# A change to a kernel

A Trainium2 kernel in raw Bass. Each change is traced through the code before it is run; then its result is given, and at the end why.

## The inputs

From the reference program:

~~~python
D_MODEL = 1024
BATCH = 1
SEQ = 512
DEPTH = 1
MLA_HEADS = 4
QK_NOPE_DIM = 64
QK_ROPE_DIM = 32
V_HEAD_DIM = 64
Q_RANK = D_MODEL // 4
KV_RANK = D_MODEL // 8
ROPE_BASE = 10000.0
Q_BLOCK = 128
SG_GROUPS = 4
SG_WIDTH = D_MODEL // 4
SG_CHUNK = 128
CONV_WIDTH = D_MODEL // 4
CONV_K = 3
POOL_WINDOWS = (2, 4, 8, 16)
POOL_WIDTH = D_MODEL // 4
POOL_GROUP = POOL_WIDTH // 4
N_BRANCH = 4
D_FF = 4 * D_MODEL
EPS = 1e-6
N_IN = Q_RANK + KV_RANK + QK_ROPE_DIM + 2 * SG_WIDTH + 3 * CONV_WIDTH + POOL_WIDTH + N_BRANCH * D_MODEL
_first_inputs = first_inputs
_narrow_inputs = first_inputs
N_HEADS_ATTN = 8
HEAD_DIM_ATTN = 64
V_DIM_ATTN = 2 * HEAD_DIM_ATTN
ATTN_WIDTH = N_HEADS_ATTN * V_DIM_ATTN
SSM_WIDTH = D_MODEL
SSM_HEADDIM = 64
N_HEADS_SSM = SSM_WIDTH // SSM_HEADDIM
SSM_GROUPS = 4
SSM_HEADS_PER_GROUP = N_HEADS_SSM // SSM_GROUPS
SSM_STATE = 128
CONV_WIDTH_2 = 5
CONV_CH = SSM_WIDTH + 2 * SSM_GROUPS * SSM_STATE
CHUNK = 128
D_MIX = ATTN_WIDTH + SSM_WIDTH
def setup_inputs(seed=0):
    out = dict(first_inputs(seed))
    for name, value in second_inputs(seed + 1).items():
        if name != "x":
            out[name + "_2"] = value
    for name, value in third_inputs(seed + 2).items():
        if name != "x":
            out[name + "_3"] = value
    return out
def setup_inputs(seed=0):
    import zlib
    import numpy as np
    out = dict(_drawn_inputs(seed))
    spreads = {}
    factors = {'cmp_pe_v_3': 4.774, 'ln1_g_3': 2.701, 'moe_b_group_3': 7.665}
    for name, (base, spread) in spreads.items():
        noise = np.random.default_rng([zlib.crc32(name.encode()), seed]).standard_normal(out[name].shape)
        drawn = base * np.exp(spread * noise) if base else spread * noise
        out[name] = __import__('jax').numpy.asarray(drawn.astype(out[name].dtype))
    for name, factor in factors.items():
        out[name] = (out[name] * factor).astype(out[name].dtype)
    return out
~~~

## The kernel

This version passes the check below. Parts that the changes do not touch are left out, as marked.

~~~python
import math
from contextlib import ExitStack
import numpy as np
import concourse.bass as bass
from concourse import mybir
F32 = mybir.dt.float32
I32 = mybir.dt.int32
U32 = mybir.dt.uint32
ALU = mybir.AluOpType
ACT = mybir.ActivationFunctionType
AX = mybir.AxisListType
P = 128
S = 512
D = 1024
NT = S // P
# ... lines 16 to 21 left out
        self.sem, self.base, self.sent = sem, 0, 0
    def up(self, by=1):
        self.sent += by
        return by
    def at(self, n):
        return self.base + n
class Core:
# ... lines 29 to 32 left out
        self.banks = [ctx.enter_context(nc.psum_tensor(f"bank{i}", [P, 512], F32)) for i in range(8)]
        self.chunks = []
        self.at = {}
# ... lines 36 to 41 left out
    def sig(self, name):
        if name not in self.signals:
            self.signals[name] = Signal(self.ctx.enter_context(self.nc.semaphore(name)))
        s = self.signals[name]
        s.base = s.sent
        return s
    def region(self, unit, off, *shape):
        n = int(np.prod(shape))
        v = self.arena[:, int(unit * UNIT) + off:int(unit * UNIT) + off + n]
        if len(shape) == 2:
            v = v.rearrange("p (a b) -> p a b", a=shape[0])
        if len(shape) == 3:
            v = v.rearrange("p (a b c) -> p a b c", a=shape[0], b=shape[1])
        return v
    def plan(self, key, *parts):
        self.at[key] = len(self.chunks)
# ... lines 58 to 81 left out
        count = 16 * sum(len(self.chunks[m][1]) for m in range(n % RING, n + 1, RING))
# ... lines 83 to 117 left out
        def _(dve):
            if before_v:
                before_v(dve, own["v"])
            emptier(dve, "v")
            if after_v:
                after_v(dve, own["v"])
        @block.scalar
        def _(act):
            if before_a:
                before_a(act, own["a"])
            emptier(act, "a")
# ... lines 129 to 131 left out
        def _(sync):
            c.load_weights(sync)
# ... lines 134 to 140 left out
def turns(c, sources):
    def run(pe, bank):
        at = 0
        for s in sources:
            q, m = s.shape
            last = pe.transpose(bank[0:m, at:at + q], s, c.ident[0:q, 0:q])
            at += q
        return last
    return run
# ... lines 150 to 166 left out
    squared, mean, root, done = (c.sig(x) for x in ("squares_summed", "mean_ready", "root_ready", "inverse_ready"))
    n = len(sources)
    width = sources[0].shape[1]
    with c.nc.Block() as block:
        @block.scalar
        def _(act):
            for i, s in enumerate(sources):
                act.activation(junk[:, 0:s.shape[1]], s, ACT.Square, accum_out=out[:,
                        i:i + 1]).then_inc(squared.sem, squared.up())
                act.wait_ge(squared.sem, squared.sent)
            act.wait_ge(mean.sem, mean.at(n))
            act.activation(out[:, 0:n], out[:, 0:n], ACT.Sqrt).then_inc(root.sem, root.up())
        @block.vector
        def _(dve):
            dve.wait_ge(squared.sem, squared.at(n))
            for i, s in enumerate(sources):
                dve.tensor_scalar(out[:, i:i + 1], out[:, i:i + 1], 1.0 / s.shape[1], eps, ALU.mult,
                                  ALU.add).then_inc(mean.sem, mean.up())
            dve.wait_ge(root.sem, root.at(1))
            dve.reciprocal(out[:, 0:n], out[:, 0:n]).then_inc(done.sem, done.up())
        @block.sync
        def _(sync):
            c.load_weights(sync)
def to_features(c, source, dst, gain=None, width=D):
# ... lines 191 to 201 left out
ATT_WORK = 5 * 512 + 16
TURN_LAG, MIX_LAG = 4, 5
def attention(c, units, work):
    probs = work[:, 0:1536].rearrange("p (a b) -> p a b", a=3)
    turned = work[:, 1536:2560].rearrange("p (a b) -> p a b", a=2)
    high, total = work[:, 2560:2568], work[:, 2568:2576]
    high_of, total_of = lambda u: high[:, u % 8:u % 8 + 1], lambda u: total[:, u % 8:u % 8 + 1]
    scores, peak, exps, flipped, copied, mixed, finished = (c.sig(n) for n in (
        "scores_ready", "peak_ready", "probs_ready", "probs_turned", "turned_copied", "mixed_ready", "output_written"))
    masked, highest, inverted = c.sig("mask_added"), c.sig("maximum_ready"), c.sig("inverse_ready")
    factor_ready = {}
    N = len(units)
    def tiles(keys):
        return [(k, min(P, keys - k)) for k in range(0, keys, P)]
# ... lines 216 to 228 left out
                    for k, m in tiles(units[w]["keys"]):
# ... lines 230 to 236 left out
                    ks, vs = tiles(units[w]["keys"]), units[w]["values"]
# ... lines 238 to 253 left out
                    dve.tensor_scalar(high_of(u - 1), high_of(u - 1), -units[u - 1]["scale"], None,
                                      ALU.mult).then_inc(peak.sem, peak.up())
# ... lines 256 to 262 left out
                    dve.tensor_reduce(high_of(u), bank[:, 0:units[u]["keys"]], AX.X,
                                      ALU.max).then_inc(highest.sem, highest.up())
# ... lines 265 to 286 left out
                    n = len(tiles(units[w]["keys"])) * P
# ... lines 288 to 297 left out
        def _(sync):
            c.load_weights(sync)
def products_by_tile(c, pe, keys, hidden, tail, filled, ready, turned, source, follow=None, first_turned=(), freed=(),
                     route=None, last_input=None):
    total, k0 = hidden.shape[1], 0
# ... lines 303 to 309 left out
        signal, count = ready(i)
# ... lines 311 to 351 left out
def down_and_layer_norm(c, keys, hidden, gain_row, bias_row, rows, eps, tail=1,
                        meanwhile=None, follow=None, route=None):
    x, xT = c.x, c.xT
    stats, mv, sd, shift = layer_norm_numbers(c)
    gain, bias = rows[:, 0, :], rows[:, 1, :]
    filled, got, var, root, scaled, centred, gained, normed, turned, emptied = (c.sig(n) for n in (
        "bank_filled", "rows_loaded_scalar", "variance_ready", "root_ready", "scale_ready", "rows_centred",
        "gain_applied", "normed", "rows_turned", "bank_emptied_by_scalar"))
# ... lines 360 to 365 left out
        def _(pe):
            products_by_tile(c, pe, keys, hidden, tail, filled, ready, turned, lambda i: x[:, i, :], follow,
                             ((emptied, 4),), ((emptied_v, 1), (emptied, 5)),
                             lambda i: route.pe(pe, i, emptied_v, emptied) if route else None)
            if route:
                route.count_products(pe)
# ... lines 372 to 415 left out
        def _(pool):
            if meanwhile:
                meanwhile(pool)
            pool.wait_ge(got.sem, got.at(32))
            for i in range(NT - 1):
                pool.wait_ge(gained.sem, gained.at(i + 1))
                pool.tensor_tensor(x[:, i, :], x[:, i, :], bias, ALU.add).then_inc(normed.sem, normed.up())
# ... lines 423 to 450 left out
        def _(sync):
            c.load_weights(sync)
            if route:
                route.transfers(sync)
def copy_to_view(eng, dst, src):
    if hasattr(eng, "activation"):
        return eng.activation(dst, src, ACT.Copy)
    return eng.tensor_copy(dst, src)
def down_and_rms_norm(c, keys, hidden, gain_row, rows, eps, next_gain=None, tail=1, follow=None, opening=None):
# ... lines 460 to 462 left out
    gain, work, junk = rows[:, 0, :], rows[:, 1, :], rows[:, 2, :]
    filled, got, squared, mean, root, added, squared2, scale, normed, turned, emptied = (c.sig(n) for n in (
        "bank_filled", "rows_loaded_scalar", "squares_summed", "mean_ready", "root_ready", "term_added",
        "new_squares_summed", "scale_ready", "normed", "rows_turned", "bank_emptied_by_scalar"))
# ... lines 467 to 473 left out
        def _(pe):
            products_by_tile(c, pe, keys, hidden, tail, filled, lambda i: (ready, ready.at(i + 1)), turned, source,
                             follow, ((emptied_v, 4),) if again else ((emptied_v, 2), (emptied, 2)),
                             ((emptied_v, 6),) if again else ((emptied_v, 3), (emptied, 3)),
                             last_input=opening[1] if opening else None)
# ... lines 479 to 554 left out
        def _(sync):
            c.load_weights(sync)
HEADS, NOPE, ROPE, VDIM, QR, KVR = 4, 64, 32, 64, 256, 128
# ... lines 558 to 585 left out
def tokens_from(c, key, xT, cols, dsts, empties=None, who=None, last=True):
# ... lines 587 to 605 left out
    def __init__(self, c, steps, xT, combos, sums, parts, n_parts=4, follows=False):
# ... lines 607 to 617 left out
        self.product, self.summed, self.combined, self.first_copied, self.fifth_copied = (c.sig(tag + n) for n in (
            "product_done", "weights_summed", "activations_summed", "first_product_copied", "fifth_product_copied"))
# ... lines 620 to 622 left out
        self.weighed, self.between, self.held, self.leaves, self.left_at = None, None, None, False, None
        self.order, self.opened, self.finished = (c.sig(tag + n) for n in ("vector_order", "gates_open",
                                                                           "scalar_order"))
# ... lines 626 to 632 left out
        at = self.AHEAD.index((n, number)) if self.follows and n < 2 else 7 * n + self.ORDER.index(number)
# ... lines 634 to 712 left out
    def start(self, dve, turned=()):
# ... lines 714 to 716 left out
        for signal, count in turned:
# ... lines 718 to 729 left out
        first, (fifth, both, three) = self.first_of(n), self.parts[1:4]
# ... lines 731 to 785 left out
        _, _, kind, dsts = self.steps[-1]
# ... lines 787 to 848 left out
    def __init__(self, c, steps, xT, combos, sums, parts, n_parts=4, tables=None, asides=None):
# ... lines 850 to 852 left out
        for signal, count in turned:
# ... lines 854 to 858 left out
        for signal, count in freed:
# ... lines 860 to 885 left out
        total = hidden.shape[1]
# ... lines 887 to 893 left out
        self.product, self.summed, self.combined, self.first_copied, self.fifth_copied = (c.sig(n) for n in (
            "product_done", "weights_summed", "activations_summed", "first_product_copied", "fifth_product_copied"))
# ... lines 896 to 940 left out
        product, summed, combined = self.product, self.summed, self.combined
# ... lines 942 to 961 left out
        first, fifth, both, three = self.parts
# ... lines 963 to 1013 left out
    def tiles(self, pe, filled, used, ready, turned, source, copied, follow, route=None):
# ... lines 1015 to 1064 left out
def sevens_and_layer_norm(c, name, hidden, gain_row, bias_row, rows, made, eps, follow, before=None,
                          sums=(5, 0), rest=((5, 3072), (5, 3584), (9, 2048), (9, 2560)), route=None,
                          closing=None):
    x, xT = c.x, c.xT
    stats, mv, sd, shift = layer_norm_numbers(c)
    gain, bias = rows[:, 0, :], rows[:, 1, :]
    filled, got, var, root, scaled, centred, gained, normed, turned, emptied = (c.sig(n) for n in (
        "bank_filled", "rows_loaded_scalar", "variance_ready", "root_ready", "scale_ready", "rows_centred",
        "gain_applied", "normed", "rows_turned", "bank_emptied_by_scalar"))
# ... lines 1074 to 1081 left out
        def _(pe):
            for n in range(len(sevens.steps)):
                if before and n == 1:
                    before.wait_for_copies(pe)
                sevens.pe(pe, n, (lambda j: before.pe(pe, j)) if before and n == 0 else None)
            sevens.tiles(pe, filled, used, ready, turned, lambda i: x[:, i, :],
                         lambda i: ((emptied_v, i + 1), (emptied, i + 1)) if route else ((emptied, 2 * i + 2),), follow,
                         (lambda i: route.pe(pe, i, emptied_v, emptied)) if route else None)
            if route:
                route.count_products(pe)
# ... lines 1092 to 1163 left out
        def _(pool):
            if route:
                route.prepare(pool)
            pool.wait_ge(got.sem, got.at(32))
            for i in range(NT - 1):
                pool.wait_ge(gained.sem, gained.at(i + 1))
                pool.tensor_tensor(x[:, i, :], x[:, i, :], bias, ALU.add).then_inc(normed.sem, normed.up())
# ... lines 1171 to 1201 left out
        def _(sync):
            c.load_weights(sync)
            if route:
                route.transfers(sync)
# ... lines 1206 to 1218 left out
        def _(pe):
            for n in range(len(sevens.steps)):
                sevens.pe(pe, n)
            sevens.tiles(pe, filled, used, lambda i: (added, added.at(i + 1)), turned, lambda i: x[:, i, :],
                         lambda i: ((emptied_v, i + 1), (emptied, i + 1)), follow)
# ... lines 1224 to 1271 left out
            def _(pool):
                pool.wait_ge(added.sem, added.at(NT))
                follow.tables(pool)
# ... lines 1275 to 1300 left out
        def _(sync):
            c.load_weights(sync)
# ... lines 1303 to 1356 left out
        def _(sync):
            for i in range(NT):
                sync.dma_start(c.x[:, i, :], a["x"][0, i * P:(i + 1) * P, :]).then_inc(x_loaded[i].sem, x_loaded[i].up(16))
            sync.wait_ge(made.sem, made.at(3))
            for dst, src in moves[0::2]:
                sync.dma_start(dst, src).then_inc(loaded.sem, loaded.up(16))
            c.load_weights(sync)
# ... lines 1364 to 1523 left out
        def _(dve):
            sevens.start(dve)
            sevens.dve(dve, 0)
            sevens.dve(dve, 1)
            dve.wait_ge(sevens.c11_done.sem, sevens.c11_done.at(2))
            dve.wait_ge(sevens.c21_done.sem, sevens.c21_done.at(2))
            convolve_and_pool(c, dve, convpool, branches, count, inverted, order)
            sevens.dve(dve, 2)
# ... lines 1532 to 1551 left out
        def _(pool):
            tables(pool)
        @block.sync
        def _(sync):
            c.load_weights(sync)
# ... lines 1557 to 1592 left out
        def _(act):
            for n in range(len(pairs)):
                if n:
                    sevens.weighed = (weighed, weighed.at(4 * n))
                sevens.act(act, n)
# ... lines 1598 to 1622 left out
        def _(sync):
            branch_weights(sync)
            c.load_weights(sync)
# ... lines 1626 to 1806 left out
def latent_attention(c, branches):
    E = NOPE + ROPE
# ... lines 1809 to 1866 left out
AH, AHD, AVD = 8, 64, 128
# ... lines 1868 to 1981 left out
        def _(pool):
            for h in range(AH):
                if h >= 4:
                    pool.wait_ge(lowest.sem, lowest.at(2 * NT * (h - 3)))
                pool.tensor_scalar(biased[h % 4], dist, -slopes[h] / scale, None,
                                   ALU.mult).then_inc(biases.sem, biases.up())
# ... lines 1988 to 2071 left out
        def _(sync):
            c.load_weights(sync)
# ... lines 2074 to 2098 left out
        def _(pe):
            for i in range(NT):
                if aside:
                    aside(pe, i)
                pe.wait_ge(normed.sem, normed.at(i + 1))
                for h, (k, m) in enumerate(halves):
                    for j in range(m):
                        last = pe.transpose(c.banks[(i * H + h) % 8][:, j * P:(j + 1) * P],
                                            y[:, i, (k + j) * P:(k + j + 1) * P], c.ident[:, :])
                    last.then_inc(turned.sem, turned.up())
# ... lines 2109 to 2112 left out
            def _(pool):
                for i in range(NT):
                    pool.tensor_tensor(y[:, i, :], y[:, i, :], before[:, i, :], ALU.mult).then_inc(multiplied.sem,
                                                                                                   multiplied.up())
# ... lines 2117 to 2190 left out
        def _(sync):
            c.load_weights(sync)
# ... lines 2193 to 2326 left out
def state_space(c, a, mixT, heads):
# ... lines 2328 to 2525 left out
        def _(pool):
            tables(pool)
        @block.sync
        def _(sync):
            c.load_weights(sync)
# ... lines 2531 to 2560 left out
    E = c.region(11, 1024, 4, 512)
# ... lines 2562 to 2592 left out
    def decay_group(n, i, g):
# ... lines 2594 to 2603 left out
        def empty(act, bank, order):
            for r in range(4):
                last = act.activation(e[:, r * P:(r + 1) * P], bank[:, r * P:(r + 1) * P], ACT.Exp,
                                      bias=base[:, i, 4 * g + r:4 * g + r + 1])
# ... lines 2608 to 2645 left out
    def add_carried(dve, n):
        i, g = n // SG, n % SG
        lo, hi = min(i, NT - 1 - i), max(i, NT - 1 - i)
        scaled = c.signals["bank_emptied_by_scalar"]
        dve.wait_ge(skipped.sem, skipped.at(hi + 1))
        dve.wait_ge(scaled.sem, scaled.at(by_scalar["carried", n]))
        o = y[:, lo:hi + 1:hi - lo, g * 256:(g + 1) * 256]
        return dve.tensor_tensor(o, o, tmp[:, n % 2, :].rearrange("p (t e) -> p t e", t=2), ALU.add)
    def carried_group(n, i, g):
        tiles = ((0, i), (1, NT - 1 - i)) if i < NT - 1 - i else ((1, NT - 1 - i), (0, i))
# ... lines 2656 to 2660 left out
        def empty(act, bank, order):
            added = c.signals["bank_emptied_by_vector"]
            if n - 2 >= SG:
                act.wait_ge(added.sem, added.at(by_vector["y", (n - 2) // SG, (n - 2) % SG]))
            for k, (d, tile) in enumerate(tiles):
                for r in range(4):
                    h, lo = 4 * g + r, k * 256 + r * SHD
                    last = act.activation(tmp[:, n % 2, lo:lo + SHD], bank[:, lo:lo + SHD], ACT.Copy,
                                          scale=grow[:, d, tile, h:h + 1])
# ... lines 2670 to 2688 left out
NH, NHD, NG = 8, 64, 2
NCMP, CSTRIDE, CBLOCK = 31, 16, 32
HH, SUB = 4, 32
NSUB = S // SUB
XH, XD, MEM = 4, 256, 256
EPS3 = 1e-6
# ... lines 2695 to 2713 left out
class Memory:
    def __init__(self, c, mem):
        self.c, self.mem = c, mem
# ... lines 2717 to 2738 stand in the diff
        w, bank = self.c.weights(pe, key)[0], self.c.banks[banks[j % 4 // 2]]
        first = j % 2 == 0 or (half is not None and j == 3)
# ... lines 2741 to 2764 left out
def third_mixers(c, a, down2_hidden, down2_left):
    nc, xT = c.nc, c.xT
    qT = c.region(5, 0, 4, S)
    kS, kW = c.region(5, 2048, NG, S), c.region(5, 3072, NG, S)
    kC, vC = c.region(6, 0, NG, S), c.region(6, 1024, NG, S)
    vS, vW = c.region(6, 2048, NT, 128), c.region(6, 2560, NT, 128)
    gates = c.region(6, 3072, NT, 24)
    hq, hk = c.region(7, 0, HH, S), c.region(7, 2048, HH, S)
    hf, hv = c.region(8, 0, HH, S), c.region(8, 2048, NT, 512)
    hgate = c.region(9, 0, NT, 512)
    lb, one_less = c.lower_bound, c.one_less
    mixT = c.region(10, 0, 8, S)
# ... lines 2777 to 2802 left out
    def values_and_gates(i):
        def run(act, bank, order):
            act.activation(vW[:, i, :], bank[:, 0:P], ACT.Copy).then_inc(order.sem, order.up())
# ... lines 2806 to 2811 left out
    mem = c.spare.rearrange("p (i d) -> p i d", i=2)
    def second_weights(pool):
        for n, k in enumerate(("cmp_w2_k_3", "cmp_w2_v_3")):
            pool.dma_start(w2[n], a[k][0].rearrange("(k p) n -> p k n", p=P)).then_inc(got.sem, got.up(16))
        pool.dma_start(mem, a["mem_3"][0].rearrange("(i p) d -> p i d", p=P)).then_inc(got.sem, got.up(16))
        gated.full_masks(pool)
        pool.wait_ge(got.sem, got.at(48))
    blocks = compressed_blocks(c)
    gated = GatedStart(c, hq, hk, hf, lb, one_less)
    place_added = c.sig("term_added")
    def add_places(dve, order):
        dve.wait_ge(c.signals["bank_emptied_by_vector"].sem, c.signals["bank_emptied_by_vector"].at(2))
        for n, (src, pe_name) in enumerate(((kC, "cmp_pe_k_3"), (vC, "cmp_pe_v_3"))):
            for g in range(NG):
                for m in range(2):
                    half = slice(m * 8, m * 8 + 8)
                    tokens = src[:, g, m * CSTRIDE:m * CSTRIDE + NCMP * CSTRIDE].rearrange(
                        "p (n k two) -> p k n two", k=8, two=2)[:, :, :, 0]
                    dst = blocks[n][:, half, g * NCMP:(g + 1) * NCMP]
                    dve.tensor_tensor(dst, tokens, c.col[pe_name][:, half].unsqueeze(2).to_broadcast([P, 8, NCMP]),
                                      ALU.add).then_inc(place_added.sem, place_added.up())
        dve.wait_ge(place_added.sem, place_added.at(8))
# ... lines 2834 to 2875 stand in the diff
                    if t >= 2:
                        pe.wait_ge(lowest.sem, lowest.at(2 * (t - 2) + 2))
                    for a in range(2):
# ... lines 2879 to 2916 stand in the diff
                    hidden = masks[1][:, S - n:S] if b else masks[0][:, i, :]
                    for a in range(2):
                        dve.wait_ge(scores.sem, scores.at(2 * t + a + 1))
                        if t >= 2:
                            dve.wait_ge(exps.sem, exps.at(2 * (t - 2) + a + 1))
                        dve.tensor_tensor_reduce(
# ... lines 2923 to 2955 stand in the diff
                    j, i, b = units[t]
# ... lines 2957 to 2970 stand in the diff
def compressed_blocks(c):
    return [c.region(10, n * 1024, CBLOCK // 2, NG * NCMP) for n in range(2)]
def sparse_attention(c, a, w2, blocks, qT, kS, kW, vS, vW, gates, mixT, memory, gated):
    nc = c.nc
    kcmp = c.region(6, 3168, NG, NCMP)
    vcmp = c.region(6, 3232, NG, NHD)
    hidden = [c.region(6, 3360, 2, NG * NCMP), c.region(6, 3490, 2, NG * NCMP)]
    width = NG * NCMP
    rows = [slice(64 * n, 64 * n + width) for n in range(2)]
    by_block = c.region(10, 2048, 256)
    keys = ("cmp_w1_k_3", "cmp_w1_v_3")
# ... lines 2982 to 3011 left out
    hide, causal = c.region(11, ATT_WORK, NT, NCMP), c.region(11, 2048, S)
    seen = c.small[:, 112:113]
    made = c.sig("iota_made")
    def masks_and_gates(pool):
        pool.memset(seen, 1.0).then_inc(made.sem, made.up())
        pool.memset(hide, 0.0).then_inc(made.sem, made.up())
        pool.memset(causal[:, 0:S - P], 0.0).then_inc(made.sem, made.up())
        pool.tensor_copy(causal[:, S - P:S], c.keep_le[:, :]).then_inc(made.sem, made.up())
# ... lines 3020 to 3022 left out
        pool.affine_select(out=hide, in_=hide, compare_op=ALU.is_ge, fill=NEG, base=-(CBLOCK - 1),
                           pattern=[[P, NT], [-CSTRIDE, NCMP]], channel_multiplier=1).then_inc(made.sem, made.up())
        pool.wait_ge(made.sem, made.at(6))
# ... lines 3026 to 3035 stand in the diff
    def __init__(self, c, hq, hk, hf, lb, one_less):
        self.c, self.hq, self.hk, self.hf, self.lb, self.one_less = c, hq, hk, hf, lb, one_less
        self.q_first = c.region(1, 2048, HH, S)
        self.full, self.masks = c.region(11, 3200, 6, P), c.region(1, 768, 6, 32)
        self.blocks = c.region(11, 0, NT * HH, P)
    def full_masks(self, pool):
# ... lines 3042 to 3061 left out
        pool.tensor_copy(full[:, 0, :], self.c.ident[:, :]).then_inc(made.sem, made.up())
        pool.wait_ge(made.sem, made.sent)
    def keys(self, act, order):
        act.activation(self.c.small[:, 97:98], self.c.ones[:, 0:1], ACT.Gelu_apprx_tanh).then_inc(order.sem, order.up())
        for h in range(HH):
            act.activation(self.hk[:, h, :], self.hk[:, h, :], ACT.Copy,
                           scale=self.one_less[:, h:h + 1]).then_inc(order.sem, order.up())
        act.wait_ge(order.sem, order.sent)
    def forget_and_masks(self, dve, order):
        hf, flat = self.hf, lambda t: t.rearrange("p h s -> p (h s)")
        for h in range(HH):
            dve.tensor_scalar(hf[:, h, :], hf[:, h, :], self.one_less[:, h:h + 1], self.lb[:, h:h + 1], ALU.mult,
                              ALU.add).then_inc(order.sem, order.up())
        dve.wait_ge(order.sem, order.sent)
        dve.tensor_tensor(flat(self.q_first), flat(self.hq), flat(hf), ALU.mult).then_inc(order.sem, order.up())
# ... lines 3077 to 3087 stand in the diff
    q_of = [gated.q_first] + [c.region(5, 0, HH, S) if v % 2 == 0 else hq for v in range(1, 8)]
    k_of = [hk if v % 2 == 0 else c.region(5, 2048, HH, S) for v in range(8)]
    halves = lambda t, span: flat(t).rearrange("p (n two l) -> p n two l", two=2, l=span)
    totals, at = [flat(hf)], 0
# ... lines 3092 to 3095 left out
    masks, blocks = gated.masks, gated.blocks
# ... lines 3097 to 3099 left out
    near, far = [c.banks[n] for n in range(6)], [c.banks[n] for n in (6, 7, 0, 1)]
    grown, copied, spanned = (c.sig(n) for n in ("decays_grown", "halves_copied", "span_products_done"))
    picked, spread, turned, k_copied = (c.sig(n) for n in (
        "products_masked", "attention_spread", "rows_turned", "keys_copied"))
    gained, state_ready, order, filled, emptied = (c.sig(n) for n in (
# ... lines 3105 to 3111 stand in the diff
                for i in range(NT):
                    for h in range(HH):
                        for m in range(4):
                            cols = slice(i * P + 32 * m, i * P + 32 * m + 32)
                            at = (i * HH + h) * 32
                            last = pe.matmul(bank[32 * m:32 * m + 32, at:at + 32], k[:, h, cols], q[:, h, cols],
# ... lines 3118 to 3124 stand in the diff
                    memory.keys(pe, n // 2, (6, 7 if n < 6 else 4), n % 2)
                if span == 32:
                    pe.wait_ge(memory.copied.sem, memory.copied.at(2))
# ... lines 3128 to 3147 left out
            for i in range(NT - 1):
                if i == 2:
                    pe.wait_ge(memory.copied.sem, memory.copied.at(3))
# ... lines 3151 to 3161 left out
            for i in range(NT):
                if i:
                    pe.wait_ge(state_ready.sem, state_ready.at(i))
                for h in range(HH):
                    cols = slice(h * P, (h + 1) * P)
# ... lines 3167 to 3173 left out
        def _(dve):
# ... lines 3175 to 3201 left out
            for i in range(NT - 1):
                dve.wait_ge(turned.sem, turned.at(i + 1))
                dve.tensor_copy(kt[:, i, :], near[2 + i][:, :]).then_inc(k_copied.sem, k_copied.up())
            decay = totals[7].rearrange("p (h i) -> p h i", h=HH)
            dve.wait_ge(order.sem, order.sent)
            for i in range(NT - 1):
# ... lines 3208 to 3214 left out
                dve.tensor_tensor(four(i), four(i - 1), decay[:, :, i].unsqueeze(2).to_broadcast([P, HH, P]),
                                  ALU.mult).then_inc(order.sem, order.up())
# ... lines 3217 to 3222 stand in the diff
                act.wait_ge(spanned.sem, spanned.at(v + 1))
                if v:
                    act.wait_ge(grown.sem, grown.at(2 * v))
                    act.wait_ge(copied.sem, copied.at(2 * v))
                act.activation(halves(q_of[v + 1], span)[:, :, 0, :], halves(q_of[v], span)[:, :, 0, :],
# ... lines 3228 to 3236 stand in the diff
            act.wait_ge(spanned.sem, spanned.at(LAST))
            for i in range(NT):
                src = far[i][:, :].rearrange("p (h t) -> p h t", h=HH)
                dst = blocks[:, i * HH:(i + 1) * HH, :]
                for r, cols in ((slice(0, 32), slice(32, 64)), (slice(64, 96), slice(96, 128)),
                                (slice(0, 64), slice(64, 128))):
                    act.activation(dst[r, :, cols], src[r, :, cols], ACT.Copy).then_inc(spread.sem, spread.up())
            for i in range(NT):
                act.wait_ge(filled.sem, filled.at(i + 1))
                act.activation(out[:, i, :], far[i][:, :], ACT.Copy).then_inc(emptied.sem, emptied.up())
            act.wait_ge(emptied.sem, emptied.at(NT))
# ... lines 3248 to 3255 stand in the diff
    v = c.region(7, 0, 2, D)
    out, outT = c.region(8, 0, NT, D), c.region(9, 0, 8, S)
# ... lines 3258 to 3265 left out
    units = []
# ... lines 3267 to 3284 left out
MAX_PAIRS = 32
class Router:
# ... lines 3287 to 3317 left out
    def prepare(self, pool):
        c, a = self.c, self.a
        made, got = self.made, self.got
        pool.dma_start(self.bias[:, 0:NGR], a["moe_b_group_3"][0].partition_broadcast(P)).then_inc(got.sem, got.up(16))
        pool.dma_start(self.bias[:, 8:40], a["moe_b_expert_3"][0].partition_broadcast(P)).then_inc(got.sem, got.up(16))
# ... lines 3323 to 3325 left out
        pool.memset(self.bias[:, NGR:8], NEG).then_inc(made.sem, made.up())
# ... lines 3327 to 3600 left out
def expert_pairs(c, a, route, slots, number_slots, pair_tokens, by_slot, by_pair, result):
# ... lines 3602 to 3612 left out
    numbers = nc.dram_tensor("slots_and_weights", (P, 2 * 2 * NT), F32).ap()
# ... lines 3614 to 4040 left out
~~~

## The check

Each version is built for the chip and then run in the instruction-level simulator with its race detector on. The run must end, and the outputs must be finite and agree with the reference within bounds. A version can fail by a data race, a semaphore race, a deadlock, NaN or inf, wrong values, a read of memory that it has not written, or a refusal by the build. The simulator fills memory that was never written with NaN and refuses most reads of bytes that still belong to an earlier tile. The race detector takes semaphore waits and drains, with what follows from them, as order. Queue order serves between TensorE's matmuls and transposes, except in the row-tile case below; on another engine it does not order a compute instruction's write after an earlier compute instruction's read, whatever the distance. It also counts as data races, when nothing orders them, two engines on one PSUM bank and 32-partition quadrant, reads included; two matmuls from different row tiles of one tiling mode into one bank and quadrant; and two Pool instructions in which different Q7 cores both read or both write the same 16 partitions, the cores being counted from each operand's start partition. A wait on an engine's compute instruction covers its earlier compute instructions. Most reads of SBUF or PSUM bytes last written under another tensor's name are refused, padding included.

## Change 1, to the kernel above

~~~diff
--- before.py
+++ after.py
@@ -2717,22 +2717,21 @@
         self.T, self.kT = c.region(6, 2048, 8, MEM), c.region(9, 2048, 8, MEM)
         self.turned, self.turns_copied = c.sig("features_turned"), c.sig("features_copied_scalar")
         self.made, self.copied = c.sig("memory_keys_made"), c.sig("memory_keys_copied")
-    def turns(self, pe, i):
-        if i:
-            return
+    def turns(self, pe):
         for n in range(4):
             for j in range(4):
                 at = (4 * (n % 2) + j) * P
-                last = pe.transpose(self.c.banks[4 + n][:, j * P:(j + 1) * P], self.mem[:, n // 2, at:at + P],
+                last = pe.transpose(self.c.banks[n][:, j * P:(j + 1) * P], self.mem[:, n // 2, at:at + P],
                                     self.c.ident[:, :])
             last.then_inc(self.turned.sem, self.turned.up())
-    def copy_turns(self, eng, n):
+    def copy_turns(self, eng, n, room_free, count):
+        eng.wait_ge(room_free, count)
         eng.wait_ge(self.turned.sem, self.turned.at(n + 1))
         k, i = 4 * (n % 2), n // 2
         copy_to_view(eng, self.T[:, k:k + 4, i * P:(i + 1) * P],
-                     self.c.banks[4 + n][:, :].rearrange("p (k t) -> p k t",
-                                                         k=4)).then_inc(self.turns_copied.sem, self.turns_copied.up())
-        if n == 3:
+                     self.c.banks[n][:, :].rearrange("p (k t) -> p k t",
+                                                     k=4)).then_inc(self.turns_copied.sem, self.turns_copied.up())
+        if n >= 2:
             eng.wait_ge(self.turns_copied.sem, self.turns_copied.at(4))
     def keys(self, pe, j, banks, half=None):
         key = ("xa_wk_3", 512 * (j // 4))
@@ -2834,42 +2833,50 @@
     bank_groups(c, groups, meanwhile=second_weights, after_v=add_places)
     memory = Memory(c, mem)
     sparse_attention(c, a, w2, blocks, qT, kS, kW, vS, vW, gates, mixT, memory, gated)
-    gated_recurrence(c, hq, hk, hf, hv, hgate, mixT, memory, gated)
+    gated_recurrence(c, hq, hk, hf, hv, hgate, mixT, memory, gated, c.region(11, 2912, S), c.small[:, 113:114])
     qT = c.region(5, 0, 8, S)
     steps = [(("xa_wq_3", n * P), False, "copied", feature_quarters(qT[:, n:n + 4, :])) for n in (0, 4)]
     sevens_and_layer_norm(c, "w_out_3", mixT, a["ln1_g_3"][0], a["ln1_b_3"][0], c.region(9, 0, 2, D),
                           c.region(7, 0, NT, D), EPS2, Follower(c, steps, xT, (10, 0), (8, 0), (11, 0)),
                           rest=((5, 3072), (5, 3584), (8, 3072), (8, 3584)))
     return cross_attention(c, memory, qT)
-def branch_attention(c, qT, keys, values, masks, gates, out):
+def branch_attention(c, qT, keys, values, masks, gates, oT, gain, squares, memory, eps):
     scale = NHD ** -0.5
-    units = [(j, i, b) for j in range(NH // 2) for i in range(NT) for b in (1, 2, 0)]
+    units = [(j, i, b) for j in range(NH // 2) for b in (1, 2, 0) for i in range(NT)]
     N = len(units)
+    BATCHES = N // (NH // 2) // 2
     width = lambda i, b: (i + 1) * P if b else NCMP
-    tiles = lambda i, b: [(k, P) for k in range(0, (i + 1) * P, P)] if b else [(0, NCMP)]
-    negated = [[c.region(10, (2 * s + a) * 512, S) for a in range(2)] for s in range(2)]
-    probs = [[c.region(10, 2048 + (2 * s + a) * 512, S) for a in range(2)] for s in range(2)]
-    turned = [[c.region(11, (2 * s + a) * 512, S) for a in range(2)] for s in range(2)]
+    tiles = lambda i, b: [(k, P) for k in range(i + 1)] if b else [(0, NCMP)]
+    negated = [[c.region(9, 2048 + (2 * s + a) * 512, S) for a in range(2)] for s in range(2)]
+    probs = [c.region(10, 2048, 2, S), c.region(10, 3072, 2, S), c.region(1, 960, 2, S)]
+    turned = [[c.region(slot, 1024 * a, NT, 2 * P) for a in range(2)] for slot in (6, 11)]
     least, total, factor = (c.region(11, 2800 + 32 * n, 24) for n in range(3))
-    weighed = [c.region(1, 384 * n, 6, NHD) for n in range(2)]
     least_of = lambda t, a: least[:, 2 * (t % 8) + a:2 * (t % 8) + a + 1]
-    total_of = lambda t, a: total[:, 6 * (t // 3 % 4) + 3 * a + units[t][2]:6 * (t // 3 % 4) + 3 * a + units[t][2] + 1]
-    scores, lowest, exps, flipped, copied_a, copied_v, added, inverted, scaled, summed, finished = (
+    total_of = lambda t, a: total[:, 2 * (t % 8) + a:2 * (t % 8) + a + 1]
+    pair_of = lambda row, t: row[:, 2 * (t % 8):2 * (t % 8) + 2]
+    scores, lowest, exps, flipped, copied_a, copied_v, mixed, inverted, weighted, scaled, finished, squared, added = (
         c.sig(n) for n in ("scores_ready", "maximum_ready", "probs_ready", "probs_turned", "turned_copied",
-                           "turned_copied_vector", "mixed_ready", "inverse_ready", "ratio_ready", "branches_weighed",
-                           "output_written"))
+                           "turned_copied_vector", "mixed_ready", "inverse_ready", "ratio_ready", "probs_scaled",
+                           "output_written", "output_squared", "squares_added"))
     rooted = c.sig("scalar_order")
     def copy_turned(eng, u, a):
         j, i, b = units[u]
-        m, n = (P, (i + 1) * P) if b else (NCMP, P)
+        m = P if b else NCMP
+        n = len(tiles(i, b))
         eng.wait_ge(flipped.sem, flipped.at(2 * u + a + 1))
-        if u >= 2:
-            eng.wait_ge(added.sem, added.at(u - 1))
-        return copy_to_view(eng, turned[u % 2][a][0:m, 0:n], c.banks[4 + a][0:m, 0:n])
+        if u >= 4:
+            eng.wait_ge(mixed.sem, mixed.at(u // 2 - 1))
+        return copy_to_view(eng, turned[u // 2 % 2][a][0:m, 0:n, i % 2 * P:(i % 2 + 1) * P],
+                            c.banks[4 + a][0:m, 0:n * P].rearrange("p (k t) -> p k t", k=n))
+    def add_square(pool, j):
+        pool.wait_ge(squared.sem, squared.at(j + 1))
+        if j >= 2:
+            pool.wait_ge(added.sem, added.at(j - 1))
+        pool.tensor_tensor(squares[0], squares[0], squares[1 + (j - 1) % 2], ALU.add).then_inc(added.sem, added.up())
     with c.nc.Block() as block:
         @block.tensor
         def _(pe):
-            for t in range(N + 3):
+            for t in range(N + 4):
                 if t < N:
                     j, i, b = units[t]
                     n = width(i, b)
@@ -2879,38 +2886,42 @@
                         r = slice(a * NHD, (a + 1) * NHD)
                         pe.matmul(c.banks[2 * (t % 2) + a][:, 0:n], qT[r, j, i * P:(i + 1) * P], keys[b][r, j // 2, 0:n],
                                   start=True, stop=True).then_inc(scores.sem, scores.up())
-                u = t - 2
+                u = t - 3
                 if 0 <= u < N:
                     j, i, b = units[u]
+                    pe.wait_ge(scaled.sem, scaled.at(u + 1))
                     for a in range(2):
-                        pe.wait_ge(exps.sem, exps.at(2 * u + a + 1))
                         if u:
                             copied = (copied_a, copied_v)[a]
                             pe.wait_ge(copied.sem, copied.at(u))
                         for k, m in tiles(i, b):
-                            last = pe.transpose(c.banks[4 + a][0:m, k:k + P], probs[u % 2][a][:, k:k + m], c.ident[:, :])
+                            last = pe.transpose(c.banks[4 + a][0:m, k * P:(k + 1) * P],
+                                                probs[u % 3][:, a, k * P:k * P + m], c.ident[:, :])
                         last.then_inc(flipped.sem, flipped.up())
-                u = t - 3
-                if u >= 0:
+                u = t - 4
+                if u >= 0 and u % 2:
                     j, i, b = units[u]
-                    g = u // 3
                     pe.wait_ge(copied_a.sem, copied_a.at(u + 1))
                     pe.wait_ge(copied_v.sem, copied_v.at(u + 1))
-                    if u % 3 == 0 and g >= 2:
-                        pe.wait_ge(finished.sem, finished.at(g - 1))
-                    bank = c.banks[6 + g % 2]
-                    for a in range(2):
-                        at = (3 * a + b) * NHD
-                        cols = slice((j // 2) * NHD, (j // 2 + 1) * NHD)
-                        for n, (k, m) in enumerate(tiles(i, b)):
-                            value = values[b][:, k // P, cols] if b else values[0][0:m, j // 2, :]
-                            last = pe.matmul(bank[:, at:at + NHD], turned[u % 2][a][0:m, k:k + P], value,
-                                             start=u % 3 == 0 and a == 0 and n == 0, stop=n == len(tiles(i, b)) - 1,
+                    if u % (2 * BATCHES) == 1 and j >= 2:
+                        pe.wait_ge(finished.sem, finished.at(j - 1))
+                        pe.wait_ge(squared.sem, squared.at(j - 1))
+                    bank = c.banks[6 + j % 2]
+                    group = slice((j // 2) * NHD, (j // 2 + 1) * NHD)
+                    for k, m in tiles(i, b):
+                        late = P if b and k == i else 0
+                        for a in range(2):
+                            value = values[b][:, k, group] if b else values[0][0:m, j // 2, :]
+                            last = pe.matmul(bank[a * NHD:(a + 1) * NHD, (i - 1) * P + late:(i + 1) * P], value,
+                                             turned[u // 2 % 2][a][0:m, k, late:2 * P],
+                                             start=u % (2 * BATCHES) == 1 and k == 0, stop=k == len(tiles(i, b)) - 1,
                                              skip_group_check=True)
-                    last.then_inc(added.sem, added.up())
+                    last.then_inc(mixed.sem, mixed.up())
+            pe.wait_ge(lowest.sem, lowest.at(2 * N))
+            memory.turns(pe)
         @block.vector
         def _(dve):
-            for t in range(N + 4):
+            for t in range(N + 6):
                 if t < N:
                     j, i, b = units[t]
                     n = width(i, b)
@@ -2923,33 +2934,32 @@
                             out=negated[t % 2][a][:, 0:n], in0=c.banks[2 * (t % 2) + a][:, 0:n], in1=hidden, scale=-scale,
                             scalar=3e38, op0=ALU.add, op1=ALU.min,
                             accum_out=least_of(t, a)).then_inc(lowest.sem, lowest.up())
-                u = t - 2
+                u = t - 1
+                if 0 <= u < N:
+                    dve.wait_ge(exps.sem, exps.at(2 * u + 2))
+                    dve.reciprocal(pair_of(factor, u), pair_of(total, u)).then_inc(inverted.sem, inverted.up())
+                u = t - 3
                 if 0 <= u < N:
                     copy_turned(dve, u, 1).then_inc(copied_v.sem, copied_v.up())
-                u = t - 4
-                if u >= 0 and u % 3 == 2:
+                u = t - 1
+                if 0 <= u < N:
                     j, i, b = units[u]
-                    g = u // 3
-                    sums, f = total[:, 6 * (g % 4):6 * (g % 4) + 6], factor[:, 6 * (g % 4):6 * (g % 4) + 6]
-                    dve.wait_ge(exps.sem, exps.at(2 * u + 2))
-                    dve.reciprocal(f, sums).then_inc(inverted.sem, inverted.up())
-                    dve.wait_ge(inverted.sem, inverted.at(g + 1))
-                    dve.tensor_tensor(f, f, gates[:, i, 6 * j:6 * j + 6], ALU.mult).then_inc(scaled.sem, scaled.up())
-                    dve.wait_ge(scaled.sem, scaled.at(g + 1))
-                    dve.wait_ge(added.sem, added.at(u + 1))
-                    if g >= 2:
-                        dve.wait_ge(finished.sem, finished.at(g - 1))
-                    dve.tensor_tensor(weighed[g % 2], c.banks[6 + g % 2][:, 0:6 * NHD].rearrange("p (n e) -> p n e", n=6),
-                                      f.unsqueeze(2).to_broadcast([P, 6, NHD]), ALU.mult).then_inc(summed.sem, summed.up())
-                    dve.wait_ge(summed.sem, summed.at(g + 1))
-                    dve.tensor_reduce(out[:, i, 2 * j * NHD:2 * (j + 1) * NHD].rearrange("p (a e) -> p a e", a=2),
-                                      weighed[g % 2].rearrange("p (a b) e -> p a e b", a=2), AX.X,
-                                      ALU.add).then_inc(finished.sem, finished.up())
-            dve.wait_ge(finished.sem, finished.at(N // 3))
+                    dve.wait_ge(inverted.sem, inverted.at(u + 1))
+                    dve.tensor_tensor(pair_of(factor, u), pair_of(factor, u), gates[:, i, 6 * j + b:6 * j + b + 4:3],
+                                      ALU.mult).then_inc(weighted.sem, weighted.up())
+                u = t - 5
+                if u >= 0 and u % (2 * BATCHES) == 2 * BATCHES - 1:
+                    j = units[u][0]
+                    dve.wait_ge(mixed.sem, mixed.at(BATCHES * (j + 1)))
+                    dve.tensor_scalar(oT[:, j, :], c.banks[6 + j % 2][:, :], gain[:, j:j + 1], None,
+                                      ALU.mult).then_inc(finished.sem, finished.up())
+            memory.copy_turns(dve, 1, mixed.sem, mixed.at(N // 2))
+            memory.copy_turns(dve, 3, mixed.sem, mixed.at(N // 2))
+            dve.wait_ge(finished.sem, finished.at(NH // 2))
         @block.scalar
         def _(act):
-            for t in range(N + 2):
-                u = t - 2
+            for t in range(N + 6):
+                u = t - 3
                 if 0 <= u < N:
                     copy_turned(act, u, 0).then_inc(copied_a.sem, copied_a.up())
                 if t < N:
@@ -2957,14 +2967,36 @@
                     n = width(i, b)
                     for a in range(2):
                         act.wait_ge(lowest.sem, lowest.at(2 * t + a + 1))
-                        if t >= 2:
-                            act.wait_ge(flipped.sem, flipped.at(2 * (t - 2) + a + 1))
-                        if t >= 12:
-                            act.wait_ge(scaled.sem, scaled.at(t // 3 - 3))
-                        act.activation(probs[t % 2][a][:, 0:n], negated[t % 2][a][:, 0:n], ACT.Exp, bias=least_of(t, a),
+                        if t >= 3:
+                            act.wait_ge(flipped.sem, flipped.at(2 * (t - 3) + 2))
+                        act.activation(probs[t % 3][:, a, 0:n], negated[t % 2][a][:, 0:n], ACT.Exp, bias=least_of(t, a),
                                        scale=-1.0, accum_out=total_of(t, a)).then_inc(exps.sem, exps.up())
+                u = t - 5
+                if u >= 0 and u % (2 * BATCHES) == 2 * BATCHES - 1:
+                    j = units[u][0]
+                    act.wait_ge(finished.sem, finished.at(j + 1))
+                    if j >= 2:
+                        act.wait_ge(added.sem, added.at(j - 1))
+                    act.activation(squares[0 if j == 0 else 1 + (j - 1) % 2], c.banks[6 + j % 2][:, :],
+                                   ACT.Square).then_inc(squared.sem, squared.up())
+            memory.copy_turns(act, 0, mixed.sem, mixed.at(N // 2))
+            memory.copy_turns(act, 2, mixed.sem, mixed.at(N // 2))
             act.activation(c.small[:, 96:97], c.ones[:, 0:1], ACT.Sqrt).then_inc(rooted.sem, rooted.up())
             act.wait_ge(rooted.sem, rooted.at(1))
+        @block.gpsimd
+        def _(pool):
+            pool.memset(eps, EPS3)
+            for t in range(N):
+                j, i, b = units[t]
+                n = width(i, b)
+                pool.wait_ge(weighted.sem, weighted.at(t + 1))
+                pool.tensor_tensor(probs[t % 3][:, :, 0:n], probs[t % 3][:, :, 0:n],
+                                   pair_of(factor, t).unsqueeze(2).to_broadcast([P, 2, n]),
+                                   ALU.mult).then_inc(scaled.sem, scaled.up())
+                if t % (2 * BATCHES) == 8 and j >= 2:
+                    add_square(pool, j - 1)
+            add_square(pool, NH // 2 - 1)
+            pool.wait_ge(added.sem, added.at(NH // 2 - 1))
         @block.sync
         def _(sync):
             c.load_weights(sync)
@@ -3026,10 +3058,9 @@
         pool.tensor_scalar(gates[:, 0, 0:24:3], gates[:, 0, 0:24:3], seen, None, ALU.mult).then_inc(made.sem, made.up())
         pool.wait_ge(made.sem, made.at(7))
     bank_groups(c, groups, meanwhile=masks_and_gates, before_v=gated.forget_and_masks, before_a=gated.keys)
-    out = c.region(9, 2048, NT, 512)
-    branch_attention(c, qT, (kcmp, kS, kW), (vcmp, vS, vW), (hide, causal), gates, out)
-    group_rms_to_features(c, out, 1, EPS3, c.region(11, 2048, NT, 512), mixT[:, 0:4, :], c.col["nsa_norm_g_3"],
-                          aside=memory.turns, copies=memory.copy_turns, meanwhile=gated.clear_blocks)
+    squares = [c.region(11, 2912, S), c.region(11, 3424, S), c.region(1, 0, S)]
+    branch_attention(c, qT, (kcmp, kS, kW), (vcmp, vS, vW), (hide, causal), gates, mixT[:, 0:4, :],
+                     c.col["nsa_norm_g_3"], squares, memory, c.small[:, 113:114])
 class GatedStart:
     SPANS = [1, 2, 4, 8, 16, 32, 64]
     SMALL = SPANS[:5]
@@ -3077,11 +3108,7 @@
         dve.tensor_reduce(self.masks, self.full.rearrange("p r (m t) -> p r t m", m=4), AX.X,
                           ALU.add).then_inc(order.sem, order.up())
         dve.wait_ge(order.sem, order.sent)
-    def clear_blocks(self, pool):
-        cleared = self.c.sig("iota_made")
-        pool.memset(self.blocks, 0.0).then_inc(cleared.sem, cleared.up())
-        pool.wait_ge(cleared.sem, cleared.at(1))
-def gated_recurrence(c, hq, hk, hf, hv, hgate, mixT, memory, gated):
+def gated_recurrence(c, hq, hk, hf, hv, hgate, mixT, memory, gated, squares, eps):
     nc = c.nc
     spans, small = GatedStart.SPANS, GatedStart.SMALL
     flat = lambda t: t.rearrange("p h s -> p (h s)")
@@ -3105,7 +3132,14 @@
         "gain_done", "state_ready", "vector_order", "bank_filled", "bank_emptied_by_scalar"))
     tile = lambda i: slice(i * P, (i + 1) * P)
     SMALL, LAST = len(small) + 1, len(spans) + 1
+    inverse = c.region(1, 0, S)
+    cleared, square_sums, rooted, inverted = (c.sig(n) for n in (
+        "iota_made", "squares_summed", "root_ready", "inverse_ready"))
     with nc.Block() as block:
+        @block.gpsimd
+        def _(pool):
+            pool.memset(blocks, 0.0).then_inc(cleared.sem, cleared.up())
+            pool.wait_ge(cleared.sem, cleared.at(1))
         @block.tensor
         def _(pe):
             def near_products(bank, k, q):
@@ -3118,7 +3152,11 @@
                                              start=True, stop=True, skip_group_check=True)
                 last.then_inc(spanned.sem, spanned.up())
             near_products(near[0], hk, hq)
+            pe.matmul(near[5][:, :], c.ones[:, :], squares, start=True, stop=True).then_inc(square_sums.sem,
+                                                                                           square_sums.up())
             for v, span in enumerate(spans):
+                if v == 4:
+                    pe.wait_ge(rooted.sem, rooted.at(1))
                 for n in ((), (0, 1), (2,), (3,), (4, 5), (6,), (7,))[v]:
                     if n == 6:
                         pe.wait_ge(picked.sem, picked.at(5))
@@ -3217,6 +3255,9 @@
                 dve.wait_ge(order.sem, order.sent)
                 dve.tensor_tensor(states[:, i, :], states[:, i, :], bank[:, :],
                                   ALU.add).then_inc(state_ready.sem, state_ready.up())
+            dve.wait_ge(rooted.sem, rooted.at(1))
+            dve.reciprocal(inverse, inverse).then_inc(inverted.sem, inverted.up())
+            dve.wait_ge(inverted.sem, inverted.at(1))
         @block.scalar
         def _(act):
             for v, span in enumerate(spans):
@@ -3228,9 +3269,14 @@
                                ACT.Copy).then_inc(copied.sem, copied.up())
                 act.activation(halves(k_of[v + 1], span)[:, :, 1, :], halves(k_of[v], span)[:, :, 1, :],
                                ACT.Copy).then_inc(copied.sem, copied.up())
+                if v == 1:
+                    act.wait_ge(square_sums.sem, square_sums.at(1))
+                    act.activation(inverse, near[5][:, :], ACT.Sqrt, bias=eps,
+                                   scale=1.0 / 512).then_inc(rooted.sem, rooted.up())
                 if v == 4:
                     memory.copy_first_keys(act)
             act.wait_ge(picked.sem, picked.at(SMALL))
+            act.wait_ge(cleared.sem, cleared.at(1))
             for m in range(4):
                 r = slice(32 * m, 32 * m + 32)
                 act.activation(blocks[r, :, r], att[r, :, :], ACT.Copy).then_inc(spread.sem, spread.up())
@@ -3248,8 +3294,14 @@
         @block.sync
         def _(sync):
             c.load_weights(sync)
+    def normed_branches(pool):
+        for j in range(NH // 2):
+            pool.tensor_tensor(mixT[:, j, :], mixT[:, j, :], inverse, ALU.mult).then_inc(normed_branch.sem,
+                                                                                        normed_branch.up())
+        pool.wait_ge(normed_branch.sem, normed_branch.at(NH // 2))
+    normed_branch = c.sig("branches_normed")
     group_rms_to_features(c, out, HH, EPS3, c.region(11, 0, NT, 512), mixT[:, 4:8, :], c.col["hg_norm_g_3"],
-                          after=hgate, aside=lambda pe, i: memory.keys(pe, 4 + i, (4, 5)),
+                          after=hgate, meanwhile=normed_branches, aside=lambda pe, i: memory.keys(pe, 4 + i, (4, 5)),
                           copies=lambda act: memory.copy_last_keys(act, (4, 5)))
 def cross_attention(c, memory, qT):
     kT, memT = memory.kT, memory.T
~~~

### Trace

1. The hunks in order.
 - `Memory.turns` moves to banks 0..3. `copy_turns` gains a wait and is split between two engines.
 - `branch_attention` reorders its units, moves `negated`, `probs`, `turned`, scales probabilities on Pool, and accumulates transposed outputs in banks 6 and 7.
 - `sparse_attention` drops its `group_rms_to_features` call, and with it `clear_blocks`.
 - `gated_recurrence` adds a Pool memset of `blocks`, a ones-matmul into `near[5]`, a Sqrt and a reciprocal into `inverse`. `normed_branches` multiplies on Pool in the next block.

2. Shapes. N = 4·3·4 = 48 and BATCHES = 48//4//2 = 6. Within one j, units are b = 1, 2, 0, each with i = 0..3. Odd units close the pairs (0,1) and (2,3). There are 13 names and 13 signal strings.

3. Are the accumulation bits right in bank 6 + j%2?
 - At u = 1 (i = 1), k = 0 uses `start` True on columns 0:256, for partitions 0:64 and then 64:128. These are different quadrants, so the second clear does not touch the first.
 - k = 1 has `late` = 128, so it adds to columns 128:256 only, which query tile 1 owns.
 - u = 3 writes 256:512 without start. The Trainium skill's PSUM page says a first matmul clears bits for the whole 2 KiB bank on its quadrants, so k = 0 overwrites there and k = 1, 2 add; k = 3 adds on 384:512.
 - At u = 5..11 everything adds. For b = 0, m = 31 and both halves of `turned` are written. All 512 columns are written before `oT` reads them.
 - K = 31 and K = 128 both start at row 0, so no second row tile appears.

4. Is `turned` fully written where it is read? For pair (2,3), unit i = 2 writes k 0..2 in columns 0:128 and i = 3 writes k 0..3 in columns 128:256. At k = 3 the read starts at column 128. The pair (0,1) behaves likewise. Reuse: u = 4 waits `mixed` at 1, which batch 0 raises. The slot of u = 47 waits for 22, which is batch 21. Closed.

5. Probability ring of three. ACT at t waits `flipped` 2(t−3)+2. That transpose followed `scaled` t−2, which is the Pool write to the same slot, so ACT's overwrite comes after both accesses. PE reads only columns inside n, all written by ACT and rescaled by Pool. `total` and `factor` have eight slots; the chain exps(u) → flipped(u−3) → scaled(u−3) → weighted(u−3) covers the reuse. The gate slice 6j+b : 6j+b+4 : 3 selects 6j+b and 6j+b+3, the old 3a+b order; its largest stop is 24.

6. Can the pipeline lock?
 - At PE trip t, the transposes of t−3 need `weighted` from DVE trip t−2, which needs `exps` of t−3. ACT produces them after `copy_turned` of t−6. DVE's `copy_turned` of t−3 in its trip t needs PE trip t, whose inputs come from DVE trip t−2.
 - Bank reuse for j = 2 starts at u = 25, PE trip 29. `finished` 1 and `squared` 1 come at DVE and ACT trip 17, whose `mixed` 6 comes from PE trip 15.
 - Pool at t = 32 waits `squared` 2, given at ACT trip 28; ACT j = 2 at trip 40 waits `added` 1. Pool at t = 44 waits `squared` 3; ACT j = 3 at trip 52 waits `added` 2. The range N + 6 = 54 includes trip 52. No cycle.

7. Squares. j = 0 writes slot 0, j = 1 slot 1, j = 2 slot 2, j = 3 slot 1 after `added` 2, so the Pool read of slot 1 has ended. Each in-place add waits for its predecessor. `squares[0]` is raw o², while `oT` carries the gain; that is the normalisation needed. ACT reads the bank only after DVE's `finished`, so the two readers do not collide.

8. Arena overlaps. `turned` takes region 6 0:2048 (kC and vC, consumed by `add_places`) and region 11 0:2048, below `causal` at 2048. `squares` at 2912:3936 clears `factor`'s end at 2888 and covers `full` at 3200, last read in the preceding `forget_and_masks`. The third `probs` at region 1 960:1984 lies between `masks` (ends 960) and `q_first` (2048). `negated` sits in region 9 2048:4096, before kT exists. `mixT[:, 0:4]` is region 10 0:2048 and `probs` begins at 2048. Disjoint.

9. Does `T` (region 6 2048:4096) overwrite live vS, gates or kcmp? Each copy first waits `mixed` 24. That PE instruction follows all score and value reads. The gate reads are covered through PE's wait on `scaled` 48 and Pool's wait on `weighted` 48. Banks 0..3 are rewritten only after `lowest` 96. ACT takes banks 0 and 2, DVE 1 and 3. The final waits need all four increments, so their order is immaterial.

10. Gated block. `near[5]` receives the ones product early. PE waits `rooted` at v = 4. The visible key banks there are 6, 7 and 4, so bank 5 is untouched by them. ACT's Sqrt at v = 1 waits `square_sums`, raised by the matmul before the span loop, so it cannot hang on PE's v = 4 wait. Which bank each later `near_products` uses is left out, but six near banks and SMALL = 6 fit `near[5]` being used last.

11. `blocks` is now cleared on Pool within this block. ACT, the visible writer, waits `cleared` 1 before its first spread. `eps` is set by Pool ahead of its final `added` wait in the preceding block. The DVE reciprocal waits `rooted`. Pool then reads `inverse` in the following block, and the in-place multiply touches only `mixT[:, 0:4]`, while the other norm writes 4:8.

12. Operand legality. Pool touches only SBUF, with every operand starting at partition 0, so Q7 cores keep to their own partitions. DVE reads one PSUM tensor per instruction. Matmul outputs are at most 512 columns in one bank. The homes of `totals`, `att`, `states` and `out`, the widths of `ones` and `small`, and how the norm helper combines `after` with `meanwhile` are left out. An overlap with region 1 0:512 or region 11 2912:3424 cannot be shown from the printed lines.

13. No printed line leads to a fault. The riskiest new access is the accumulation into banks 6 and 7 with a single start per j, closed by the whole-bank clear at u%12 == 1 and by the `finished` and `squared` waits. The remaining risk is in the unprinted gated buffers. The forecast is a pass.

Verdict before the run: it passes the check (chance of passing: 80 in 100).

### Result

The version passed the check. It also gave the right result on a Trainium2 chip.

## Why change 1 passed

A near version failed with a data race:

~~~text
PsumBankConflict: PSUM bank conflict (core 0): DVE READ(bank6) and the earlier Activation READ(bank6) both use PSUM bank 6, partitions 0-31, and nothing orders them: the earlier instruction is Activation instruction #1067 and engine DVE is only synchronized with Activation instructions through #1063.
Prior Instruction I-14265 : ACT Activation wait:S[mixed_ready]>=54 out=[dt.float32@arena_set+47968:[[49152, 128], [1, 512]]] in=[dt.float32@bank6_set:[[512, 128], [1, 512]], 0, 1, 0] func=ActivationFunctionType.Square  update:S[output_squared]++1
[cut]
~~~

From that version to this one:

~~~diff
--- before.py
+++ after.py
@@ -2975,5 +2975,5 @@
                 if u >= 0 and u % (2 * BATCHES) == 2 * BATCHES - 1:
                     j = units[u][0]
-                    act.wait_ge(mixed.sem, mixed.at(BATCHES * (j + 1)))
+                    act.wait_ge(finished.sem, finished.at(j + 1))
                     if j >= 2:
                         act.wait_ge(added.sem, added.at(j - 1))
~~~

The place that the near version broke is the end of a j, where two engines read one output bank. DVE runs `dve.tensor_scalar(oT[:, j, :], c.banks[6 + j % 2][:, :], ...)` and ACT runs `ACT.Square` on the same `c.banks[6 + j % 2][:, :]`.

In this version ACT first does `act.wait_ge(finished.sem, finished.at(j + 1))`, and DVE's read of that bank is what increments `finished`. The two reads therefore follow one another.

The near version had `act.wait_ge(mixed.sem, mixed.at(BATCHES * (j + 1)))` there, the same count that DVE waits for. Both reads could then start once PE's last accumulation was done. The message shows this: the Square waits `mixed_ready` >= 54, reads bank6, and meets a DVE read of bank6 that nothing orders. Its output offset 47968 equals 11·4096 + 2912, the place of `squares[0]` if a region unit is 4096, so likely j = 0. The DVE instruction is not named; likely it is the `tensor_scalar`.

The rule is the check's own: two engines on one PSUM bank and quadrant count as a race, reads included. The Trainium skill's PSUM page measures ScalarE-read against VectorE-read raising a collision on trn2. No chip run of the near version is shown.

PE's rewrite of the bank for j >= 2 waits for both `finished` and `squared`.

The trace in hindsight. Step 7 decided it: it names the `finished` wait and says the two readers do not collide, which is what the near version's message confirms. Step 13 ranked the accumulation bits above that; the `finished` and `squared` waits it cites are PE's before it rewrites the bank, not ACT's wait on `finished`.

Step 6 is false in "come at DVE and ACT trip 17": with `u = t - 5` and u = 11, the trip is 16. The no-cycle finding stands.

Step 10 rested partly on a guess that `near[5]` is used last, and step 12 left the homes of several buffers and the norm helper open. The pass shows that no left-out line made a fault there that the check sees; the correct result on the chip agrees.

To carry over. When a change makes two engines read the same PSUM bank and 32-partition quadrant after one matmul group, check that waits or drains order one reader after the other, for example a wait on the other's own increment, and not only after the matmuls that both need.
